# A change to a kernel

A Trainium2 kernel in raw Bass. Each change is traced through the code before it is run; then its result is given, and at the end why.

## The inputs

From the reference program:

~~~python
D_MODEL = 1024
BATCH = 1
SEQ = 256
DEPTH = 2
GRID_W = 64
CTX_LEN = 256
D_MIX = 1024
HEAD_DIM = 64
EPS = 1e-6
A_GROUPS = 4
A_WIDTH = A_GROUPS * HEAD_DIM
CHUNK = 128
B_HEADS = 8
B_KV_HEADS = 2
B_GROUP = B_HEADS // B_KV_HEADS
B_WIDTH = B_HEADS * HEAD_DIM
B_KV_WIDTH = B_KV_HEADS * HEAD_DIM
Q_BLOCK = 128
ATTN_SCALE = HEAD_DIM ** -0.5
ROPE_THETA = 10000.0
HALF_ROT = HEAD_DIM // 2
ROPE_FREQS = HALF_ROT // 2
C_HEADS = 4
C_WIDTH = C_HEADS * HEAD_DIM
M_CHUNK = 128
F_BIAS_LO = 3.0
F_BIAS_HI = 6.0
SPLIT_SIZES = (A_WIDTH, A_WIDTH, A_WIDTH,
               B_WIDTH, B_KV_WIDTH, B_KV_WIDTH, B_WIDTH,
               C_WIDTH, C_WIDTH, C_WIDTH, C_WIDTH, C_WIDTH, 4 * C_HEADS)
D_IN = 3 * A_WIDTH + 2 * B_WIDTH + 2 * B_KV_WIDTH + 5 * C_WIDTH + 4 * C_HEADS
N_MIXERS = 4
N_HEADS = D_MODEL // HEAD_DIM
RMS_EPS = 1e-6
NEG_INF = -1e30
ATTN_QBLOCK = 128
MOBA_BLOCK = 256
MOBA_TOPK = 3
MOBA_QCHUNK = 32
MLA_HEADS = N_HEADS
MLA_Q_LORA = 3 * D_MODEL // 8
def setup_inputs(seed=0):
    out = dict(first_inputs(seed))
    for name, value in second_inputs(seed + 1).items():
        if name != "x":
            out[name + "_2"] = value
    return out
def setup_inputs(seed=0):
    import zlib
    import numpy as np
    out = dict(_drawn_inputs(seed))
    spreads = {}
    factors = {'b_ada': 4.994,
     'g_norm': 6.622,
     'b_s': 8.0,
     'g_q': 8.0,
     'g_k': 8.0,
     'g_head': 8.0,
     'norm_mix_2': 5.507,
     'norm_final_2': 2.846,
     'b_q_norm_2': 8.0,
     'b_kv_norm_2': 8.0,
     'ffn_conv_b_2': 3.706}
    for name, (base, spread) in spreads.items():
        noise = np.random.default_rng([zlib.crc32(name.encode()), seed]).standard_normal(out[name].shape)
        drawn = base * np.exp(spread * noise) if base else spread * noise
        out[name] = jnp.asarray(drawn.astype(out[name].dtype))
    for name, factor in factors.items():
        out[name] = (out[name] * factor).astype(out[name].dtype)
    return out
~~~

## The kernel

This version passes the check below. Parts that the changes do not touch are left out, as marked.

~~~python
from contextlib import ExitStack
import numpy as np
import concourse.bass as bass
from concourse import mybir
F32 = mybir.dt.float32
F32R = mybir.dt.float32r
ALU = mybir.AluOpType
ACT = mybir.ActivationFunctionType
AXX = mybir.AxisListType.X
P = 128
D = 1024
KD = D // P
SEQ, CTX = 256, 256
# ... lines 14 to 28 left out
    at = 0
    for name, n in (("b_ada", 48), ("g_norm", 16), ("g_final", 8), ("norm_mix", 16), ("norm_ffn", 16),
                    ("norm_final", 8), ("q_norm", 3), ("kv_norm", 2), ("g_head", 4), ("conv_b", 44),
                    ("conv_w", 132), ("cond", 16), ("g_qk", 4)):
        VEC[name] = at
        at += n
    return at
NVEC = _vec_layout()
CON = {}
def _con_layout():
# ... lines 39 to 45 stand in the diff
    return at
NCON = _con_layout()
def shape_constants():
    c = np.zeros((P, NCON), np.float32)
    def put(name, a, rows=slice(0, P)):
        lo, hi = CON[name]
        c[rows, lo:hi] = a
    i, j = np.arange(P)[:, None], np.arange(P)[None, :]
    put("ident", (i == j))
    put("cond_rows", (i % 32 == j)[:, 0:2])
    put("blk", (i // 64 == j // 64))
    put("low", np.where(j <= i, 0, NEG))
    put("up", np.where(j >= i, 0, NEG))
    put("low01", j <= i)
    row = np.arange(P)
    gate_row, max_row = row % 64 < 16, (row % 64 >= 32) & (row % 64 < 48)
    used = (gate_row | max_row)[:, None]
    put("chunk_of", used & (row[:, None] % 16 // 4 == np.arange(4)))
    put("head_of", used & (row[:, None] % 4 == np.array(HEAD_ORDER)))
    put("row_gate", gate_row[:, None])
    put("row_one", max_row[:, None])
    put("row_sign", (gate_row.astype(np.float32) - max_row)[:, None])
    put("up01", j >= i)
    def rot(half):
# ... lines 70 to 76 stand in the diff
    put("duprot", np.concatenate([np.take(r16, 64 * kv + np.arange(P) % 64, axis=1) for kv in range(2)], 1))
    t = np.arange(SEQ)
    f16 = (np.float32(THETA) ** (-np.arange(16, dtype=np.float32) / 16)).astype(np.float32)
    d = np.arange(P) % 64
    pos = np.where(d[:, None] < 32, t[None] // GRID_W, t[None] % GRID_W).astype(np.float32)
    ang = pos * f16[d % 16][:, None]
    put("cos1", np.cos(ang))
    put("sin1", np.sin(ang))
# ... lines 85 to 91 stand in the diff
    put("sinm", np.sin(ang))
    return c
ADA, IN, OUT, QKV, WO_A, LAT, UQ, UKV, WO_B, FFN_ORDER = 12, 13, 4, 12, 4, 3, 3, 2, 4, 33
def ffn_order():
    order = [("gate", 0), ("up", 0)]
    for c in range(NF):
        if c + 1 < NF:
            order += [("gate", c + 1), ("up", c + 1)]
# ... lines 100 to 103 left out
IN_NAMES = (("ck", "bkv", "cv", "bq0", "bq1", "cq", "au", "av", "az", "bz0", "bz1", "cz", "co"),
# ... lines 105 to 122 left out
    def raises(self, key, by=1):
        sem = self.sem(key[0])
        self.value[key[0]] += by
        assert key not in self.reached, key
        self.reached[key] = self.value[key[0]]
        return sem, by
    def when(self, key):
        return self.sem(key[0]), 1 if self.known is None else self.known[key]
    def due(self, eng, *keys):
        points = []
        for key in keys:
            while not isinstance(key, list) and key in self.alias:
                key = self.alias[key]
            if isinstance(key, list):
                points += self.due(eng, *key)
            elif key is not None:
                sem, value = self.when(key)
                who = (str(eng.engine), key[0])
                if self.seen.get(who, 0) < value:
                    self.seen[who] = value
                    points.append((sem, value))
        return points
class Use:
    def __init__(self, mem, name, n, fill, free, before):
        self.mem, self.empty = mem, before
        kind = name.rstrip("0123456789")
        self.full = (f"{kind}_filled_by_{fill}", name, n)
        self.read = {who: (f"{kind}_read_by_{who}", name, n) for who in free}
        self.freed = list(self.read.values())
class Buffer:
    def __init__(self, name, mem):
        self.name, self.mem, self.n, self.before = name, mem, 0, []
    def take(self, fill, free):
        u = Use(self.mem, self.name, self.n, fill, free, self.before)
        self.n += 1
        self.before = u.freed
        return u
# ... lines 160 to 162 left out
    def take(self, fill, free=("dve",)):
        self.n += 1
        return self.buffers[(self.n - 1) % len(self.buffers)].take(fill, free)
# ... lines 166 to 171 left out
class Piece:
    pass
def program(nc, known, stream, vecs, con, x_in, gate_w, gate_b, b_s, w_s, last_gain, out):
    with ExitStack() as ctx:
        sg = Signals(nc, ctx, known)
        raises, when, due, alias = sg.raises, sg.when, sg.due, sg.alias
# ... lines 178 to 188 left out
        PROJ = sb("PROJ", [P, 21 * T])
# ... lines 190 to 222 left out
        def con_(name):
            return C[:, CON[name][0]:CON[name][1]]
# ... lines 225 to 230 left out
        def spread(ap, n, to):
            return ap.unsqueeze(2).broadcast_to([ap.shape[0], n, to])
        def factor(i):
            return flat(KDUP[:])[:, SEQ * i:SEQ * (i + 1)]
# ... lines 235 to 237 left out
        ident = con_("ident")
# ... lines 239 to 249 left out
        SPARE = Ring("spare", [PROJ[:, 6144 + 512 * i:6656 + 512 * i] for i in range(4)])
# ... lines 251 to 256 left out
        class Chunk:
            pass
        in_ring = []
        def take(n, split=True, at=None):
            got = []
            for j in range(n):
                c = Chunk()
                c.i = len(chunks)
                if at is None:
                    r = len(in_ring) % RAW
                    c.raw = raw[r]
                    c.loaded = (f"raw{r}_loaded", c.i)
                    c.before = in_ring[-RAW] if len(in_ring) >= RAW else None
                    in_ring.append(c)
                else:
                    c.raw = at[j]
                    c.loaded = (f"borrowed{c.i}_loaded", c.i)
                    c.before = None
                c.used = None
                c.split = split
                if split:
                    c.s = len(split_list)
                    c.w = (whi[c.s % SPLIT], wlo[c.s % SPLIT])
                    c.hi = [("weight_hi_made", c.s, h) for h in range(2)]
                    c.lo = [("weight_lo_made", c.s, h) for h in range(2)]
                    split_list.append(c)
                chunks.append(c)
                got.append(c)
            return got
# ... lines 286 to 316 left out
        def keep_clock(e, bank, n, *after):
            for point in due(e, ("ones_set",), *after):
                e.wait_ge(*point)
            for _ in range(n):
# ... lines 321 to 331 left out
        class AdaPair:
            def __init__(self, l, i, cs, room):
                self.l, self.i, self.cs, self.room = l, i, cs, room
                for c in cs:
                    c.used = ("ada_chunk_used", c.i)
            def take(self, ring, copied_by="dve"):
                self.row, self.turned = ring.take("pe", (copied_by,)), ring.take("pe", ("dve",))
            def multiply(self, e, n):
                c, row = self.cs[n], self.row
# ... lines 341 to 348 left out
            def copy_rows(self, e, who="dve"):
                for point in due(e, self.cs[0].used, self.cs[1].used):
                    e.wait_ge(*point)
                copy_out(who, self.room, self.row.mem[:]).then_inc(*raises(self.row.read[who]))
            def turn(self, e):
                for point in due(e, self.row.freed, self.turned.empty, ("ident_loaded",)):
                    e.wait_ge(*point)
                for j, src in enumerate((2, 3, 0, 1) if self.i < 4 else range(4)):
                    mm = nc.tensor.matmul(self.turned.mem[:, 2 * j:2 * j + 2], self.room[:, P * src:P * (src + 1)],
                                          con_("cond_rows"), start=True, stop=True, skip_group_check=True)
# ... lines 359 to 382 left out
        class AdaBeside:
# ... lines 384 to 386 left out
            def take_step(self, n):
                if n % 2 == 0 and n // 2 < len(self.pairs):
                    self.pairs[n // 2].take(self.ring)
            def split_first(self, e, who):
                pass
            def pe_step(self, e, n):
                if n % 2 == 0 and n > 0:
                    self.pairs[n // 2 - 1].turn(e)
                if n < 2 * len(self.pairs):
                    self.pairs[n // 2].multiply(e, n % 2)
            def step(self, e, who, n):
                if who == "dve":
                    if n % 2 == 0 and n > 0:
                        self.pairs[n // 2 - 1].add_bias(e)
                    if n % 2:
                        self.pairs[n // 2].copy_rows(e)
                split = split_hi if who == "act" else split_lo
                if n == self.steps - 2:
                    split(e, self.after.s + 0.5)
# ... lines 406 to 549 left out
        def norm(name, src, nk, n, width, ready, gain, shift=None, dst=0, op_free=None, in_place=False,
                 gain_ready=None):
# ... lines 552 to 715 left out
        def scaled_operand(name, src, nk, gain, ready, op_free, lo, dst=0, summed=None, gain_ready=None, given_by=None):
# ... lines 717 to 860 left out
        def fm_jobs(c, n, who, evict, first_token=0, order=range(KD)):
# ... lines 862 to 868 left out
        def tm_parts(c, lo, n, tts, at=0, first_token=0):
# ... lines 870 to 875 left out
        def copy_out(who, ins_out, ins_in, func=ACT.Copy, scale=1.0):
# ... lines 877 to 879 left out
        def projections(l, op_block, chunks_in):
            n = T if l == 0 else SEQ
            cs = dict(zip(IN_NAMES[l], chunks_in))
# ... lines 883 to 987 left out
        class HeadNorms:
# ... lines 989 to 1003 left out
            def scale(self, b):
                l, (at, m, g, ready), st = self.l, self.blocks[b], stage(f"qk{self.l}_scale")
                t, tot = self.t[b], self.ring.take("pe", ("act",))
                def pe(e):
                    for point in due(e, t.full, tot.empty, ("constants_loaded",)):
                        e.wait_ge(*point)
                    nc.tensor.matmul(tot.mem[:, 0:m], con_("blk"), t.mem[:, 0:m], start=True, stop=True).then_inc(
# ... lines 1011 to 1028 left out
            def rotate_keys(self):
# ... lines 1030 to 1033 left out
                def pe(e):
                    kn = proj(KB)[:, 0, :]
                    for kv in range(2):
# ... lines 1037 to 1039 left out
                        nc.tensor.matmul(turned[kv].mem[:, 0:SEQ], con_("duprot")[:, half], kn[:, 0:SEQ], start=True,
                                         stop=True).then_inc(*raises(turned[kv].full))
                        nc.tensor.matmul(plain[kv].mem[:], con_("dup")[:, half], kn, start=True, stop=True).then_inc(
                            *raises(plain[kv].full))
                def dve(e):
                    for kv in range(2):
                        tv = t.mem[:, SEQ * kv:SEQ * (kv + 1)]
                        for point in due(e, turned[kv].full):
                            e.wait_ge(*point)
                        nc.vector.tensor_tensor(tv, turned[kv].mem[:, 0:SEQ], con_("sin1"), ALU.mult).then_inc(
# ... lines 1050 to 1057 left out
                        nc.vector.tensor_tensor(KDUP[:, kv, 0:SEQ], KDUP[:, kv, 0:SEQ], tv, ALU.add).then_inc(
                            *(raises(t.read["dve"]) if kv else tick("dve")))
                st.pe, st.dve = pe, dve
            def rotate(self, b):
                l, (at, m, g, ready), st, t = self.l, self.blocks[b], stage(f"q{self.l}_rotate"), self.t[b]
                turned = self.ring.take("pe", ("dve",))
                x = proj(at)[:, 0, 0:SEQ]
                self.q_ready[b] = t.freed
                def pe(e):
                    for point in due(e, ("head_scaled", l, b), turned.empty):
                        e.wait_ge(*point)
                    nc.tensor.matmul(turned.mem[:, 0:SEQ], con_("rot16"), x, start=True, stop=True).then_inc(
                        *raises(turned.full))
                def dve(e):
                    for point in due(e, turned.full):
                        e.wait_ge(*point)
                    nc.vector.tensor_tensor(t.mem[:, 0:SEQ], turned.mem[:, 0:SEQ], con_("sin1"), ALU.mult).then_inc(
                        *raises(turned.read["dve"]))
                    nc.vector.tensor_tensor(x, x, con_("cos1"), ALU.mult).then_inc(*tick("dve"))
                    for point in due(e, turned.freed):
                        e.wait_ge(*point)
                    e.wait_ge(*ticked("dve"))
                    nc.vector.tensor_tensor(x, x, t.mem[:, 0:SEQ], ALU.add).then_inc(*raises(t.read["dve"]))
                st.pe, st.dve = pe, dve
        GAIN_ROW, ROWS = PROJ[:, 0:D], [PROJ[:, D + 512 * i:D + 512 * (i + 1)] for i in range(4)]
        MASK = [GWH[:, i].rearrange("p k n -> p (k n)") for i in range(2)]
        class CausalPairs:
# ... lines 1085 to 1089 left out
            def take_step(self, n):
                what, p = n
                if what == "score":
                    self.S[p] = [b.take("pe", ("act",)) for b in banks[2:4]]
                    self.E[p] = [b.take("act", ("pe",)) for b in tile.buffers[2 * (p % 4):2 * (p % 4) + 2]]
                    self.E[p][0].freed[:] = [self.E[p][1].read["pe"]]
                if what == "turn":
                    self.T[p] = [b.take("pe", (self.turned_by,)) for b in banks[4:6]]
                    self.full[p] = [(f"turned_by_{self.turned_by}", self.name, p)]
                    for r in range(2):
                        self.T[p][r].freed[:] = self.full[p]
                if what == "weigh":
                    self.O[p] = ORBANK.take("pe", ("act", "dve"))
            def block(self, k):
                return self.O[k].freed
            def pe_step(self, e, n):
# ... lines 1106 to 1145 left out
            def step(self, e, who, n):
                (self.act_step if who == "act" else self.dve_step)(e, *n)
# ... lines 1148 to 1196 left out
            def pool_step(self, e, n):
                what, p = n
                if what == "norm":
                    for point in due(e, ("sum_inverted", self.name, p)):
                        e.wait_ge(*point)
                    for r in range(2):
                        for b, (at, n) in enumerate(((0, P), (P, SEQ))):
                            x, i = self.E[p][r].mem[:, at:at + n], 2 * b + r
                            nc.gpsimd.tensor_tensor(x, x, STAT[:, p, 1, i:i + 1].broadcast_to([P, n]), ALU.mult).then_inc(
                                *raises(("p_normed", self.name, p, r) if b else ("p_part_normed", self.name, p, r)))
        class HeadPairs:
# ... lines 1208 to 1214 left out
            def take_step(self, j):
                if j < self.n:
                    self.S.append([r.take("pe", ("act",)) for r in self.rings])
                    self.E.append([tile.take("act", ("pe",)) for _ in range(2)])
                if self.lag <= j < self.n + self.lag:
                    i = j - self.lag
                    self.T.append([r.take("pe", (who,)) for r, who in zip(PAIR_TURNED, ("dve", "act"))])
                    self.O.append(self.last_outs.get(i, OPAIR).take("pe", ("dve",)))
                    e, t = self.E[i], self.T[i]
                    self.full.append([(f"turned_by_{who}", self.name, i) for who in ("dve", "act")])
                    e[0].freed[:] = [e[1].read["pe"]]
                    for r in range(2):
                        t[r].freed[:] = [self.full[i][r]]
# ... lines 1228 to 1238 left out
            def turn(self, e, j):
# ... lines 1240 to 1257 left out
            def pe_step(self, e, j):
                if j < self.n:
                    self.scores(e, j)
                if self.lag <= j < self.n + self.lag:
                    self.turn(e, j - self.lag)
# ... lines 1263 to 1294 left out
            def pool_step(self, e, j):
                n = self.blocks[j][3] * P
                for point in due(e, ("sum_inverted", self.name, j)):
                    e.wait_ge(*point)
                for r in range(2):
                    x = self.E[j][r].mem[:, 0:n]
                    nc.gpsimd.tensor_tensor(x, x, STAT[:, j % 8, 1, r:r + 1].broadcast_to([P, n]),
                                            ALU.mult).then_inc(*raises(("p_normed", self.name, j, r)))
# ... lines 1303 to 1314 left out
            def step(self, e, who, j):
                if who == "act":
                    if j < self.n:
                        self.exps(e, j)
                    if self.lag <= j < self.n + self.lag:
                        self.take_turned(e, "act", j - self.lag)
                    return
                if j < self.n:
                    self.maxima(e, j)
                if self.inverted < j <= self.n:
                    self.invert(e, j - 1)
                if self.lag <= j < self.n + self.lag:
                    self.take_turned(e, "dve", j - self.lag)
# ... lines 1328 to 1447 left out
        class Recurrent:
# ... lines 1449 to 1533 left out
            def running_maxima(self):
# ... lines 1535 to 1541 left out
                def dve(e):
# ... lines 1543 to 1557 left out
                    nc.vector.tensor_tensor(self.L.mem[:].rearrange("p (t s) -> p t s", s=P),
                                            self.S1.unsqueeze(1).broadcast_to([P, TT, P]),
                                            spread(con_("chunk_of"), TT, P), ALU.mult).then_inc(*raises(self.L.full))
# ... lines 1561 to 1605 left out
            def row_maxima(self):
# ... lines 1607 to 1614 left out
                def dve(e):
# ... lines 1616 to 1624 left out
                    nc.vector.tensor_tensor(self.Z.mem[:].rearrange("p (h t) -> p h t", t=P),
                                            self.S2.unsqueeze(1).broadcast_to([P, 4, P]),
                                            spread(con_("head_of"), 4, P), ALU.mult).then_inc(*raises(self.Z.full))
# ... lines 1628 to 1701 left out
            def begin(self, tt):
# ... lines 1703 to 1734 left out
                def dve(e):
                    for d, mask in ((0, "up"), (1, "low")):
                        for point in due(e, u.D[d].full, u.e[d].empty, ("constants_loaded",)):
                            e.wait_ge(*point)
                        nc.vector.tensor_tensor(u.e[d].mem[:].rearrange("p (h t) -> p h t", t=P),
                                                u.D[d].mem[:].rearrange("p (h t) -> p h t", t=P),
                                                con_(mask).unsqueeze(1).broadcast_to([P, 4, P]), ALU.add).then_inc(
# ... lines 1742 to 1762 left out
            def finish(self, tt):
                st, l, u = stage(f"chunk{self.l}_finish"), self.l, self.units[tt]
                A = [banks[2 + r].take("pe", ("dve",)) for r in range(2)]
# ... lines 1766 to 1773 left out
                def pe(e):
# ... lines 1775 to 1784 left out
                    mm.then_inc(*raises(A[1].full))
                def dve(e):
# ... lines 1787 to 1793 left out
                    for r in range(2):
                        w = weight(0, r).unsqueeze(3).broadcast_to([P, 2, 2, HD])
# ... lines 1796 to 1800 left out
                    for r in range(2):
                        nc.vector.tensor_tensor(DEN[:, r], DEN[:, r],
                                                v(A[r])[:, :, HD].rearrange("p (d j) -> p d j", j=2),
                                                ALU.add).then_inc(*tick("dve"))
                    for r in range(2):
                        nc.vector.tensor_tensor(X4[:, r], X4[:, r], v(A[r])[:, :, 0:HD], ALU.add).then_inc(
                            *raises(A[r].read["dve"]))
                    for point in due(e, A[1].freed):
# ... lines 1809 to 1824 left out
        class RecurrentOut:
# ... lines 1826 to 1832 left out
            def square(self):
                st, l, n, ng = stage(f"recurrent{self.l}_square"), self.l, self.n, self.ng
                self.sq = [large.take("act", ("dve",)) for _ in range(2)]
# ... lines 1836 to 1868 left out
            def turn(self):
                st, l = stage(f"recurrent{self.l}_turn"), self.l
                self.bank = [self.ring.take("pe", ("dve",)) for _ in range(2)]
# ... lines 1872 to 1912 left out
        def w_out_product(l, cs, op_block, gate):
            n = T if l == 0 else SEQ
            jobs = []
            for i, c in enumerate(cs):
# ... lines 1917 to 1929 left out
            s.limit = cs[-1].s + 3
            return s
        def added(name, cs, op_block, lo):
            jobs = []
            for i, c in enumerate(cs):
# ... lines 1935 to 1939 left out
            s.limit = cs[-1].s + 3
            return s
        class Parts:
            def __init__(self, product):
                self.product = product
            def take_step(self, n):
                pass
            def pe_step(self, e, n):
                i, ks = n
                if ks is not None:
                    self.product.fill_part(e, self.product.jobs[i], ks)
            def step(self, e, who, n):
                i, ks = n
                if ks is None:
                    self.product.empty_bank(e, who, self.product.jobs[i])
            def pool_step(self, e, n):
                pass
        class Jobs:
            def __init__(self, product, apart=False):
                self.product, self.apart = product, apart
            def take_step(self, n):
                pass
            def pe_step(self, e, n):
                what, i = n
                if what == "fill":
                    self.product.fill_bank(e, self.product.jobs[i])
                if what == "together":
                    for k in range(KD):
                        for j in i:
                            self.product.fill_part(e, self.product.jobs[j], (k,))
            def step(self, e, who, n):
                what, i = n
                if what == who:
                    self.product.empty_bank(e, who, self.product.jobs[i], ahead=who == "act" or not self.apart)
                if what == "low" and who == "dve":
                    self.product.split_next(e, who, self.product.jobs[i])
            def pool_step(self, e, n):
                pass
        def in_turn(s, plan, first):
            for what, n in plan:
                what.take_step(n)
            def pe(e):
                for what, n in plan:
                    what.pe_step(e, n)
            def act(e):
                first.split_first(e, "act")
                for what, n in plan:
                    what.step(e, "act", n)
            def dve(e):
                first.split_first(e, "dve")
                for what, n in plan:
                    what.step(e, "dve", n)
            def pool(e):
                for what, n in plan:
                    what.pool_step(e, n)
            s.pe, s.act, s.dve, s.pool = pe, act, dve, pool
        QKV_ORDER = ("q0", "k0", "v0", "q1", "k1", "q2", "k2", "q3", "k3", "v1", "v2", "v3")
        def moba_qkv(op_block, columns_ready, lo):
# ... lines 1998 to 2000 left out
            for name, c in zip(QKV_ORDER, take(QKV)):
                i = 4 * "qkv".index(name[0]) + int(name[1])
# ... lines 2003 to 2018 left out
            s.pair = [jobs[s.at[f"{c}{g}"]].u.freed for c in "qk" for g in range(4)]
            s.v_ready = [jobs[s.at[f"v{g}"]].u.freed for g in range(4)]
            s.qk, s.v = view, values
            return s
        def rotate(name, n_groups, group, nb, lhsT, cos, sin, ready, tables_ready=None):
            s = Piece()
            bank, t = {}, {}
            cs = [x.unsqueeze(1).broadcast_to([x.shape[0], nb, SEQ]) for x in (cos, sin)]
            s.ready = [[(f"{name}_rotated", i)] for i in range(n_groups)]
            def blocks_of(m):
                return m[:, 0:nb * SEQ].rearrange("p (a b) -> p a b", b=SEQ)
            def take_step(n):
                what, i = n
                if what == "turn":
                    bank[i] = ORBANK.take("pe", ("dve",))
                    t[i] = SPARE.take("dve", ("dve",))
                    alias[(f"{name}_rotated", i)] = t[i].read["dve"]
            def pe_step(e, n):
                what, i = n
                if what == "turn":
                    for point in due(e, ready(i), bank[i].empty):
                        e.wait_ge(*point)
                    nc.tensor.matmul(blocks_of(bank[i].mem), lhsT, group(i), start=True,
                                     stop=True).then_inc(*raises(bank[i].full))
            def step(e, who, n):
                what, i = n
                if who == "act":
                    return
                tv = blocks_of(t[i].mem)
                if what == "turn":
                    for point in due(e, bank[i].full, t[i].empty, tables_ready):
                        e.wait_ge(*point)
                    nc.vector.tensor_tensor(tv, blocks_of(bank[i].mem), cs[1], ALU.mult).then_inc(
                        *raises(bank[i].read["dve"]))
                else:
                    for point in due(e, bank[i].freed, (f"{name}_times_cos", i)):
                        e.wait_ge(*point)
                    nc.vector.tensor_tensor(group(i), group(i), tv, ALU.add).then_inc(*raises(t[i].read["dve"]))
            def pool_step(e, n):
                what, i = n
                if what == "turn":
                    for point in due(e, bank[i].full, tables_ready):
                        e.wait_ge(*point)
                    nc.gpsimd.tensor_tensor(group(i), group(i), cs[0], ALU.mult).then_inc(
                        *raises((f"{name}_times_cos", i)))
# ... lines 2064 to 2069 stand in the diff
                                     lo, summed=total, given_by=wo)
            op_block = operand.block
            r = factor(0)
            HH = [OPH[:, 2 * i:2 * i + 2, hidden:hidden + SEQ] for i in range(2)]
            HL = [OPL[:, 2 * i:2 * i + 2, hidden:hidden + SEQ] for i in range(2)]
            s = stage(f"ffn{l}")
            order = [(what, c, take(1)[0]) for what, c in ffn_order()]
            first = order[0][2]
            by = {(what, c): ch for what, c, ch in order}
# ... lines 2079 to 2091 left out
            rr = r.unsqueeze(1).broadcast_to([P, 2, SEQ])
# ... lines 2093 to 2262 left out
        def mla_q(which, factor_ready):
            jobs, at = [], sum(UQ_BLOCKS[:which.start])
            nbs = UQ_BLOCKS[which]
            for c, nb in zip(take(len(nbs)), nbs):
                for a in range(0, nb, 2):
# ... lines 2268 to 2271 left out
                    def evict(e, u, at=at, m=m):
                        for point in due(e, factor_ready):
                            e.wait_ge(*point)
                        nc.vector.scalar_tensor_tensor(
                            QN[:, at:at + m, :], u.mem[:, 0:m * SEQ].rearrange("p (a b) -> p a b", b=SEQ), 96 ** -0.5,
                            factor(3).unsqueeze(1).broadcast_to([P, m, SEQ]), ALU.mult,
# ... lines 2278 to 2281 left out
        def mla_k(factor_ready):
            c, = take(1)
            jobs = []
            for a in range(0, 8, 2):
                parts = [(c, lambda m, j=j: m[:, j * SEQ:(j + 1) * SEQ], 2,
                          lambda k, b=a + j: (cols(c, k, b * P, P, 1024), op(3 + k, 0, SEQ))) for j in range(2)]
                def evict(e, u, a=a):
                    for point in due(e, factor_ready):
                        e.wait_ge(*point)
                    rr = factor(2).unsqueeze(1).broadcast_to([P, 2, SEQ])
# ... lines 2292 to 2309 left out
        def mla_shared_key(ready, factor_ready):
            s = Piece()
# ... lines 2312 to 2314 left out
            def pe(e):
                for point in due(e, ready, bank.empty):
                    e.wait_ge(*point)
                nc.tensor.matmul(bank.mem[:, 0:SEQ], con_("rot16"), kr, start=True, stop=True).then_inc(
                    *raises(bank.full))
            def dve(e):
                for point in due(e, bank.full, t.empty):
                    e.wait_ge(*point)
                nc.vector.tensor_tensor(t.mem[:, 0:SEQ], bank.mem[:, 0:SEQ], con_("sinm"), ALU.mult).then_inc(
                    *raises(bank.read["dve"]))
            def pool(e):
                for point in due(e, bank.freed):
                    e.wait_ge(*point)
                nc.gpsimd.tensor_tensor(kr, kr, con_("cosm"), ALU.mult).then_inc(*tick("pool"))
# ... lines 2329 to 2332 left out
                nc.gpsimd.tensor_tensor(kr, kr, factor(0), ALU.mult).then_inc(*raises(("shared_key_given",)))
# ... lines 2334 to 2339 left out
        for i, at in enumerate(((None, area[0]), (area[1], area[2]), (area[3], area[4]), (None, None))):
# ... lines 2341 to 2346 left out
        for l in range(2):
# ... lines 2348 to 2398 left out
            else:
# ... lines 2400 to 2429 left out
                hn.rotate(0)
# ... lines 2431 to 2437 left out
            for tt in order:
# ... lines 2439 to 2441 left out
                if b:
                    hn.rotate(b - 1)
# ... lines 2444 to 2451 left out
            hn.rotate(3)
            mo = RecurrentOut(l, pr, rc.last)
            mo.square()
            if l == 0:
# ... lines 2456 to 2460 left out
                mo.turn()
# ... lines 2462 to 2469 left out
            else:
# ... lines 2471 to 2473 left out
                between = {0: lambda: (job("co_0"), gm.mix(), mo.turn(), mo.join_gates(), at.invert_first(), gm.gate()), 1: mo.gate,
                           4: lambda: weights_ahead(wo_chunks[0].s + 1)}
            kinds = ((0, 0, 4), (SEQ, 2, 2)) if l == 0 else ((0, 0, 4),)
            blocks = [(p, q0 + qt * P, kb0, nkb) for p in range(4) for q0, kb0, nkb in kinds for qt in range(2)]
# ... lines 2478 to 2481 left out
            y_keys = [[] for _ in range(8)]
# ... lines 2483 to 2518 left out
            for j, (p, *_) in enumerate(blocks):
# ... lines 2520 to 2527 left out
        def plain_norm(name, gains, k0, ready, op_free, in_place=False):
            return norm(name, x_block, KD, SEQ, D, ready, lambda v, k: vec(gains, k0 + k), op_free=op_free,
                        in_place=in_place)
        low, high = 0, SEQ
        class Extra:
            def __init__(self, pes, acts, dves, pools={}):
                self.pes, self.acts, self.dves, self.pools = pes, acts, dves, pools
            def take_step(self, n):
                pass
            def pe_step(self, e, n):
                if n in self.pes:
                    self.pes[n](e)
            def step(self, e, who, n):
                todo = self.acts if who == "act" else self.dves
                if n in todo:
                    todo[n](e)
            def pool_step(self, e, n):
                if n in self.pools:
                    self.pools[n](e)
# ... lines 2547 to 2605 left out
        def first_final_act(e):
            for i, name in enumerate(("ident", "low")):
                nc.scalar.activation(MASK[i], con_(name), ACT.Copy).then_inc(
# ... lines 2609 to 2611 left out
        def first_final_dve(e):
            pass
        normalised_stage("first_final", op0, first_final_act, first_final_dve, lambda e: (sum1.pool(e), sum2.pool(e)))
        qkv = moba_qkv(op0.block, [("moba_columns",)], high)
        alias[("moba_columns",)] = fbank.read["dve"]
        def mix0_act(e):
            inverse_root(e, "first_final", factor(0), sum1.tot.mem[:, 0:SEQ], 1.0 / D, sum1.full, sum1.tot.read["act"])
            inverse_root(e, "norm_mix0", factor(1), factor(1), 1.0 / D, sum2.tot.read["dve"], ("mix0_log",))
        def mix0_dve(e):
            r = factor(1)
            for point in due(e, ("factor_made", "first_final"), sum2.full):
                e.wait_ge(*point)
            nc.vector.tensor_tensor(r, factor(0), factor(0), ALU.mult).then_inc(*raises(("mix0_squared",)))
# ... lines 2625 to 2629 left out
            nc.vector.tensor_tensor(r, r, factor(0), ALU.mult).then_inc(*raises(("mix0_factor",)))
            e.wait_ge(*when(("mix0_factor",)))
            nc.vector.tensor_tensor(factor(2), con_("cos2"), factor(1), ALU.mult).then_inc(*raises(("moba_cos",)))
            nc.vector.tensor_tensor(factor(3), con_("sin2"), factor(1), ALU.mult).then_inc(*raises(("moba_sin",)))
        def x_normed(e):
            for k in range(KD):
                for point in due(e, op0.block(k), sum1.sq[k // 2].full, sum2.sq[k // 2].full, ("factor_made", "first_final")):
                    e.wait_ge(*point)
                x = x_block(k)
                nc.vector.scalar_tensor_tensor(x, x, vec("g_final", k), factor(0), ALU.mult,
                                               ALU.mult).then_inc(*raises(("x_normed", k)))
# ... lines 2641 to 2648 stand in the diff
                         lambda p: [rt.ready[p // 2], rt.ready[4 + p // 2]], lambda p: qkv.v_ready[p // 2],
                         "act", "dve", low)
        moba = stage("moba")
# ... lines 2652 to 2669 stand in the diff
                W(0, range(4, 5)), W(1, range(0, 2)), t_(7), w_(6), W(0, range(5, 6)), W(1, range(2, 4)), w_(7),
                W(0, range(6, 8)), W(0, None), W(1, range(4, 8)), W(1, None)]
        in_turn(moba, [item for items in plan for item in items], qkv)
        ff = ffn(0, wo, qkv.used, high, low)
        sumx = PairedSquares("norm_mix1", ("act", "dve"))
        op1 = scaled_operand("norm_mix1", x_block, KD, lambda k: vec("norm_mix", KD + k), ff.block, ff.operand_used,
                             high, summed=sumx, given_by=ff)
        normalised_stage("norm_mix1", op1, lambda e: None, lambda e: None, sumx.pool)
# ... lines 2678 to 2686 left out
        def mix1_act(e):
            inverse_root(e, "norm_mix1", factor(0), sumx.tot.mem[:, 0:SEQ], 1.0 / D, sumx.full, sumx.tot.read["act"])
        def mix1_dve(e):
            for point in due(e, sumx.tot.read["act"]):
                e.wait_ge(*point)
            nc.vector.tensor_scalar(factor(1), sumx.tot.mem[:, 0:SEQ], EPS / D, EPS * EPS, ALU.mult,
# ... lines 2693 to 2705 left out
        def latent_dve(total, out):
            def dve(e):
# ... lines 2708 to 2710 left out
                nc.vector.scalar_tensor_tensor(out, total.tot.mem[:, 0:SEQ], 1.0 / width, factor(1), ALU.mult,
# ... lines 2712 to 2718 left out
        mix1 = Extra({KVC: lambda e: turn_factor("mla", fbank2, factor(2), e, ("factor_made", "kv_norm")),
                      QF: lambda e: sumq.add(e, range(3)), KEY: key.pe, SX: sumx.add,
                      KVS: lambda e: sumkv.add(e, range(2))},
                     {X1: mix1_act, KVF: latent_act(sumkv, factor(2)), QF: latent_act(sumq, factor(3)),
                      A0: made[0][0], A1: made[1][0], A2: made[2][0]},
                     {X1: mix1_dve, KVF: latent_dve(sumkv, factor(2)),
                      KVC: lambda e: take_columns("mla", fbank2, 2, e), QF: latent_dve(sumq, factor(3)), KEY: key.dve,
# ... lines 2726 to 2741 left out
        rq = rotate("mla_rotate", 4, lambda i: QN[:, block_of[f"r{i}"]:block_of[f"r{i}"] + 1, :], 1, con_("rot16"),
                    con_("cosm"), con_("sinm"), lambda i: given[f"r{i}"])
        rows, few_rows = lambda r: slice(64 * r, 64 * r + 64), lambda p, r: slice(64 * (p % 2) + 32 * r,
                                                                                 64 * (p % 2) + 32 * r + 32)
        at = CausalPairs("mla", [lambda p, r: (QN[rows(r), block_of[f"n{p}"], :], KN[rows(r), p, :]),
                                 lambda p, r: (QN[few_rows(p, r), block_of[f"r{p // 2}"], :], lat(5)[few_rows(p, r)])],
                         lambda b, h: V3[:, b, h * HD:(h + 1) * HD],
                         lambda p: [given[f"n{p}"], rq.ready[p // 2], mk[p // 2].u.freed, ("shared_key_given",)],
                         lambda p: [mv[2 * (p // 4) + t].u.freed for t in range(2)], "dve", "pe", high)
# ... lines 2751 to 2754 left out
        L, (J, K, V_) = (lambda i: full(Jobs(la), i)), (
            lambda i, name=name: full(Jobs(mj, True), MLA_ORDER.index(f"{name}{i}")) for name in "QKV")
        Ra, Rb = (lambda i, what=what: [(rq, (what, i))] for what in ("turn", "add"))
        M = lambda i: [(mix1, i)]
        Z = lambda name: [(Jobs(mj, True), ("low", MLA_ORDER.index(name)))]
        sc, mx, ex, n_, tu, tk, we, ou = (lambda p, what=what: [(at, (what, p))] for what in (
            "score", "max", "exp", "norm", "turn", "turned", "weigh", "out"))
        W = lambda i, ks: [(beside, (i, ks))]
        plan = [[(Jobs(la), ("together", (0, 1)))], M(SX), L(0)[1:], M(A0), L(1)[1:], M(A1), M(X1), L(2)[:1], M(KVS), M(KVF), L(2)[1:], M(A2), K(0), M(KVC), M(QF), M(KEY), J(0), Ra(0), K(1),
                Rb(0), J(1),
                sc(0), mx(0), ex(0), K(2), Ra(1), K(3), Rb(1), n_(0), J(2), Z("K3"),
                sc(1), mx(1), ex(1), J(3), n_(1), Z("Q2"),
                sc(2), mx(2), ex(2), tu(0), tk(0), Ra(2), V_(0), n_(2), Rb(2), V_(1),
                sc(3), mx(3), ex(3), tu(1), tk(1), J(4), n_(3), we(0), ou(0), V_(2),
                sc(4), mx(4), ex(4), tu(2), tk(2), J(5), Z("Q5"), n_(4), we(1), ou(1), Ra(3), V_(3),
                sc(5), mx(5), Rb(3), ex(5), tu(3), tk(3), J(6), Z("V3"), n_(5), we(2), ou(2),
                sc(6), mx(6), ex(6), tu(4), tk(4), W(0, range(0, 2)), n_(6), Z("Q6"), we(3), ou(3), W(0, range(2, 3)),
                sc(7), mx(7), ex(7), tu(5), tk(5), W(1, range(0, 2)), n_(7), we(4), ou(4), W(0, range(3, 4)),
# ... lines 2773 to 2775 left out
        plan = [item for items in plan for item in items]
        in_turn(mla, plan, la)
# ... lines 2778 to 2782 left out
        def _(sp):
# ... lines 2784 to 2816 left out
        def _(pe):
# ... lines 2818 to 2821 left out
        def _(act):
# ... lines 2823 to 2826 left out
        def _(dve):
# ... lines 2828 to 2831 left out
        def _(pool):
# ... lines 2833 to 2845 left out
def lay_out(i):
# ... lines 2847 to 2866 left out
    qkv = a["a_w_qkv_2"][0]
    n = QKV // 3
    qkv_order = [n * "qkv".index(name[0]) + int(name[1]) for name in
                 ("q0", "k0", "v0", "q1", "k1", "q2", "k2", "q3", "k3", "v1", "v2", "v3")]
    s += [blocks(qkv, 256)[qkv_order], blocks(a["a_w_o_2"][0], 256)]
# ... lines 2872 to 2874 left out
        return np.stack([part[what][c] for what, c in ffn_order()])
# ... lines 2876 to 2900 left out
    return {
# ... lines 2902 to 2906 left out
        "gate_b": np.broadcast_to(a["b_gates"][None], (P, 2, 16)),
        "b_s": np.broadcast_to(b_s, (2, 2, 2, HD, P)).reshape(2, 2, P, P).transpose(2, 0, 1, 3),
        "w_s": a["w_s"].transpose(0, 3, 1, 2),
        "last_gain": np.broadcast_to(a["norm_final_2"], (P, D)),
# ... lines 2911 to 2920 left out
~~~

## The check

Each version is built for the chip and then run in the instruction-level simulator with its race detector on. The run must end, and the outputs must be finite and agree with the reference within bounds. A version can fail by a data race, a semaphore race, a deadlock, NaN or inf, wrong values, a read of memory that it has not written, or a refusal by the build. The simulator fills memory that was never written with NaN and refuses most reads of bytes that still belong to an earlier tile. The race detector takes semaphore waits and drains, with what follows from them, as order. Queue order serves between TensorE's matmuls and transposes, except in the row-tile case below; on another engine it does not order a compute instruction's write after an earlier compute instruction's read, whatever the distance. It also counts as data races, when nothing orders them, two engines on one PSUM bank and 32-partition quadrant, reads included; two matmuls from different row tiles of one tiling mode into one bank and quadrant; and two Pool instructions in which different Q7 cores both read or both write the same 16 partitions, the cores being counted from each operand's start partition. A wait on an engine's compute instruction covers its earlier compute instructions. Most reads of SBUF or PSUM bytes last written under another tensor's name are refused, padding included.

## Change 1, to the kernel above

~~~diff
--- before.py
+++ after.py
@@ -39,7 +39,7 @@
     at = 0
     for name, n in (("ident", 128), ("cond_rows", 2), ("blk", 128), ("low", 128), ("up", 128), ("low01", 128), ("up01", 128), ("chunk_of", 4), ("head_of", 4),
                     ("row_gate", 1), ("row_one", 1), ("row_sign", 1),
-                    ("rot16", 128), ("rot32", 128), ("dup", 256), ("duprot", 256),
+                    ("rot16", 128), ("dup", 256), ("duprot", 256),
                     ("cos1", 256), ("sin1", 256), ("cos2", 256), ("sin2", 256), ("cosm", 256), ("sinm", 256)):
         CON[name] = (at, at + n)
         at += n
@@ -70,7 +70,6 @@
         first = (j % (2 * half)) < half
         return np.where(first & (i == j + half), -1.0, 0.0) + np.where(~first & (i == j - half), 1.0, 0.0)
     put("rot16", rot(16))
-    put("rot32", rot(32))
     dup = [(i == 64 * kv + j % 64).astype(np.float32) for kv in range(2)]
     put("dup", np.concatenate(dup, 1))
     r16 = rot(16).astype(np.float32)
@@ -85,7 +84,7 @@
     inv = (np.float32(THETA) ** (-np.arange(0, 64, 2, dtype=np.float32) / 64)).astype(np.float32)
     ang = t[None].astype(np.float32) * inv[np.arange(P) % 32][:, None]
     put("cos2", np.cos(ang))
-    put("sin2", np.sin(ang))
+    put("sin2", np.where(d[:, None] < 32, -1.0, 1.0) * np.sin(ang))
     inv = (np.float32(THETA) ** (-np.arange(0, 32, 2, dtype=np.float32) / 32)).astype(np.float32)
     ang = t[None].astype(np.float32) * inv[np.arange(P) % 16][:, None]
     put("cosm", np.cos(ang))
@@ -2064,6 +2063,48 @@
             s.pool_step = pool_step
             s.take_step, s.pe_step, s.step = take_step, pe_step, step
             return s
+        def swap_by_dma(name, n_groups, group, cos, sin, ready, tables_ready):
+            s = Piece()
+            t = [SPARE.take("dma", ("dve",)) for _ in range(n_groups)]
+            cs = [x.unsqueeze(1).broadcast_to([P, 2, SEQ]) for x in (cos, sin)]
+            s.ready = [t[i].freed for i in range(n_groups)]
+            def swapped(i):
+                return [(f"{name}{i}_swapped", h) for h in range(4)]
+            def blocks_of(m):
+                return m.rearrange("p (a b) -> p a b", b=SEQ)
+            def take_step(n):
+                pass
+            def pe_step(e, n):
+                pass
+            def step(e, who, n):
+                what, i = n
+                if what == "swap" and who == "act":
+                    for point in due(e, ready(i), t[i].empty):
+                        e.wait_ge(*point)
+                    for h in range(4):
+                        e.dma_start(blocks_of(t[i].mem)[32 * h:32 * h + 32], group(i)[32 * (h ^ 1):32 * (h ^ 1) + 32]).then_inc(
+                            *raises(swapped(i)[h], 16))
+                if who == "act":
+                    return
+                tv = blocks_of(t[i].mem)
+                if what == "turn":
+                    for point in due(e, swapped(i)[3], tables_ready):
+                        e.wait_ge(*point)
+                    nc.vector.tensor_tensor(tv, tv, cs[1], ALU.mult).then_inc(*raises((f"{name}_times_sin", i)))
+                if what == "add":
+                    for point in due(e, (f"{name}_times_sin", i), (f"{name}_times_cos", i)):
+                        e.wait_ge(*point)
+                    nc.vector.tensor_tensor(group(i), group(i), tv, ALU.add).then_inc(*raises(t[i].read["dve"]))
+            def pool_step(e, n):
+                what, i = n
+                if what == "turn":
+                    for point in due(e, swapped(i)[3], tables_ready):
+                        e.wait_ge(*point)
+                    nc.gpsimd.tensor_tensor(group(i), group(i), cs[0], ALU.mult).then_inc(
+                        *raises((f"{name}_times_cos", i)))
+            s.pool_step = pool_step
+            s.take_step, s.pe_step, s.step = take_step, pe_step, step
+            return s
         def ffn(l, wo, op_free, lo, hidden):
             total = PairedSquares(f"ffn{l}")
             operand = scaled_operand(f"ffn{l}", x_block, KD, lambda k: vec("norm_ffn", KD * l + k), wo.block, op_free,
@@ -2641,8 +2682,8 @@
         mix0 = Extra({0: lambda e: (sum1.add(e), sum2.add(e)),
                       1: lambda e: turn_factor("moba", fbank, factor(1), e, ("mix0_factor",))},
                      {0: mix0_act}, {0: mix0_dve, 1: lambda e: take_columns("moba", fbank, 0, e), 2: x_normed})
-        rt = rotate("moba_rotate", 8, lambda i: qkv.qk[:, 2 * i:2 * i + 2, :], 2, con_("rot32"), factor(2), factor(3),
-                    lambda i: qkv.pair[i], [("moba_cos",), ("moba_sin",)])
+        rt = swap_by_dma("moba", 8, lambda i: qkv.qk[:, 2 * i:2 * i + 2, :], factor(2), factor(3),
+                         lambda i: qkv.pair[i], [("moba_cos",), ("moba_sin",)])
         rows = lambda r: slice(64 * r, 64 * r + 64)
         at = CausalPairs("moba", [lambda p, r: (qkv.qk[rows(r), p, :], qkv.qk[rows(r), 8 + p, :])],
                          lambda b, h: qkv.v[:, b, h * HD:(h + 1) * HD],
@@ -2652,18 +2693,18 @@
         wo = added("moba_out", take(WO_A), at.block, low)
         wo.begun, beside, qkv_jobs = 2, Parts(wo), Jobs(qkv)
         F, A, V_ = (lambda name, what=what: [(qkv_jobs, (what, qkv.at[name]))] for what in ("fill", "act", "dve"))
-        Ra, Rb = (lambda i, what=what: [(rt, (what, i))] for what in ("turn", "add"))
+        Rs, Ra, Rb = (lambda i, what=what: [(rt, (what, i))] for what in ("swap", "turn", "add"))
         s_, n_, t_, w_ = (lambda p, names=names: [(at, (what, p)) for what in names] for names in
                           (("score", "max", "exp"), ("norm",), ("turn", "turned"), ("weigh", "out")))
         W = lambda i, ks: [(beside, (i, ks))]
-        plan = [[(qkv_jobs, ("together", (qkv.at["q0"], qkv.at["k0"])))], A("q0"), V_("q0"), A("k0"), V_("k0"),
+        plan = [[(qkv_jobs, ("together", (qkv.at["q0"], qkv.at["k0"])))], A("q0"), Rs(0), V_("q0"), A("k0"), Rs(4), V_("k0"),
                 [(mix0, 0)], F("v0"), [(mix0, 1)], A("v0"), Ra(0), Ra(4), Rb(0), Rb(4), V_("v0"), [(mix0, 2)],
-                F("q1"), A("q1"), s_(0), V_("q1"), n_(0),
-                F("k1"), A("k1"), s_(1), V_("k1"), n_(1),
-                F("q2"), A("q2"), Ra(1), Ra(5), t_(0), Rb(1), Rb(5), V_("q2"),
-                F("k2"), w_(0), A("k2"), s_(2), t_(1), V_("k2"), n_(2),
-                F("q3"), w_(1), A("q3"), s_(3), Ra(2), Ra(6), Rb(2), Rb(6), V_("q3"), t_(2), n_(3),
-                F("k3"), A("k3"), s_(4), t_(3), V_("k3"), n_(4),
+                F("q1"), A("q1"), Rs(1), s_(0), V_("q1"), n_(0),
+                F("k1"), A("k1"), Rs(5), s_(1), V_("k1"), n_(1),
+                F("q2"), A("q2"), Rs(2), Ra(1), Ra(5), t_(0), Rb(1), Rb(5), V_("q2"),
+                F("k2"), w_(0), A("k2"), Rs(6), s_(2), t_(1), V_("k2"), n_(2),
+                F("q3"), w_(1), A("q3"), Rs(3), s_(3), Ra(2), Ra(6), Rb(2), Rb(6), V_("q3"), t_(2), n_(3),
+                F("k3"), A("k3"), Rs(7), s_(4), t_(3), V_("k3"), n_(4),
                 F("v1"), A("v1"), s_(5), Ra(3), Ra(7), t_(4), Rb(3), Rb(7), V_("v1"), n_(5),
                 F("v2"), w_(2), w_(3), A("v2"), s_(6), t_(5), V_("v2"), n_(6),
                 F("v3"), w_(4), A("v3"), s_(7), V_("v3"), n_(7), W(0, range(0, 4)), t_(6), w_(5),
~~~

### Trace

1. The hunks, in order.
 - `_con_layout`: the `rot32` columns (128) leave `CON`, so later constants move down.
 - `shape_constants`: `put("rot32", ...)` goes.
 - `shape_constants`: `sin2` takes a sign, -1 where `d < 32`.
 - New `swap_by_dma`: eight `SPARE` takes at construction, semaphores `moba0_swapped` to `moba7_swapped` and `moba_times_sin`, four DMAs per group from ACT, products on DVE and Pool.
 - `rt` becomes `swap_by_dma("moba", 8, ...)`, without the PE product or `ORBANK`.
 - `plan`: `Rs(i)` entries are added: `Rs(0)`, `Rs(4)` before `(mix0, 0)`, the others later.

2. Constants. Does anything still name `rot32`? Its only printed use was the old `rt` call, which the diff replaces. The other columns are found through `CON[name]`, so the shift is uniform. The table shrinks by 512 bytes per partition.

3. Sign of the swap. The old product gave out[j] = sum over i of R[i, j]·x[i]. With half 32 and j < 32, i = j + 32 has -1; for j from 32 to 63, i = j - 32 has +1. The DMA for h = 0 writes partitions 0..31 from 32·(0^1) = 32..63; h = 1 writes 32..63 from 0..31; h = 2 and 3 swap 64..95 with 96..127. `d = np.arange(P) % 64` is assigned above, and the new `sin2` is negated exactly for the first half of each head. `factor(3)` is `con_("sin2")` times a per-token factor, so it carries the sign. The arithmetic agrees with the old rotation.

4. The DMAs and their semaphore. Each destination is `[32, 2, 256]` in a `[P, 512]` spare slot, and the source has the same shape in `qkv.qk`. Partitions are in dim 0 on both sides, and ACT is an HWDGE issuer. The four completions raise one semaphore to 16, 32, 48, 64, and consumers wait for `swapped(i)[3]`, which is 64. Could 64 be met before one DMA has landed? The Trainium skill says a DMA's increments total 16, some posted early and the rest when data has landed. Four DMAs give at most 64 in all, so 64 needs every increment. Nothing waits at 16, 32 or 48 in the printed code.

5. In-place update against the DMA's read. Pool's `group(i) *= cs[0]` waits for `swapped(i)[3]`, so the source has been read by then. DVE's add waits for both `moba_times_sin` and `moba_times_cos`. On these accesses the order holds.

6. Slots. `SPARE` is a ring of 4: `self.buffers[(self.n - 1) % len(self.buffers)]`. The comprehension takes i = 0..7 consecutively. Whatever the ring count was on entry, t[0] and t[4] share a buffer, as do t[1] and t[5], t[2] and t[6], t[3] and t[7]. `Buffer.take` passes `self.before`, then sets `self.before = u.freed`. So `t[4].empty` is `t[0].freed`, the key `spare_read_by_dve` of t[0]. The old `rotate` took slots inside `take_step`, in plan order 0, 4, 1, 5, so groups 0 and 4 had different buffers. Is the new pairing harmless given the order of the `Rs` entries?

7. ACT's stream by hand, first trips, from the plan:
 - `("together", ...)`: no ACT eviction.
 - `A("q0")`: evicts q0.
 - `Rs(0)`: `due(e, ready(0), t[0].empty)`, four DMAs.
 - `A("k0")`: evicts k0.
 - `Rs(4)`: `due(e, ready(4), t[4].empty)`, so ACT waits for t[0]'s read by DVE.
 - `(mix0, 0)`: `mix0_act`, which calls `inverse_root(e, "first_final", ...)`.
 The wait in `Rs(4)` precedes `mix0_act` on the same queue.

8. Who raises t[0]'s read? Only the `"add"` branch: `nc.vector.tensor_tensor(group(i), group(i), tv, ALU.add).then_inc(*raises(t[i].read["dve"]))` with i = 0, plan entry `Rb(0)`. It waits for `("moba_times_sin", 0)` and `("moba_times_cos", 0)`. The first comes from DVE's `Ra(0)` and the second from Pool's `Ra(0)`, and both wait on `tables_ready`, which is `moba_cos` and `moba_sin`.

9. Who raises those? `mix0_dve`, in `factor(2), con_("cos2"), factor(1)` and its neighbour. Its first wait is `due(e, ("factor_made", "first_final"), sum2.full)`. The body of `inverse_root` is left out, but the printed call for `"first_final"` is in `mix0_act`, an ACT function. `mix0_dve` also begins with `factor(0)`, that call's output. So the tables depend on ACT reaching `(mix0, 0)`.

10. Could the wait be dropped by `seen`? `due` skips a point only if ACT has already waited for at least that value of `spare_read_by_dve`. Before `Rs(4)`, the ACT waits on this semaphore can concern only earlier spare uses, such as `t[0].empty`, whose reads come before t[0]'s. The value for t[0]'s own read is higher, so the wait is emitted. Does the shared counter reach that value by other raises? It counts raises on DVE, and t[0]'s value is fixed by its place in DVE's order, at `Rb(0)`. Later raises come after it on DVE. Nothing else supplies it.

11. Cycle. ACT at `Rs(4)` waits for DVE's `Rb(0)`. `Rb(0)` needs `Ra(0)`. `Ra(0)` needs `moba_cos` and `moba_sin` from `mix0_dve`. `mix0_dve` needs `factor_made` for `first_final`, from ACT's `mix0_act`, placed after `Rs(4)`. An engine's sequencer does not pass a blocked wait to issue a later instruction of its own queue, so no schedule breaks this.

12. Remaining pairs. `Rs(5)` waits for `Rb(1)`, which DVE reaches after `s_(1)`, while ACT's `exp` for `s_(1)` stands after `Rs(5)`; the DVE lines that would close that cycle are left out. `Rs(6)` waits for `Rb(2)`, which needs `Ra(2)` and so `swapped(2)`, issued earlier by `Rs(2)`; DVE reaches `Rb(2)` only after `s_(3)`, while ACT's `exp` of `s_(2)` and `s_(3)` follows `Rs(6)`. These look similar and are not needed for the finding.

13. Does something fail sooner? Up to the block, ACT has issued only legal DMAs into a slot whose earlier readers it awaited, after `ready(0)`. No wrong value or unordered access is met there. The semaphore total cannot be formed from the printed lines; seven or so net additions are a small risk. The forecast is that ACT stops at `Rs(4)`, with DVE and Pool waiting behind it, whether the build or the simulator reports it.

Verdict before the run: it deadlocks (chance of passing: 3 in 100).

### Result

The version deadlocked.

~~~text
DeadlockException: Deadlock detected!
simulate(): machine quiescent with 9 timeline(s) still parked — deadlock:
  Core 0: ACT waits for DVE, DVE waits for ACT.
  Core 0: ACT is stuck at I-9532 (DMACopy, kernel.py:2085): spare_read_by_dve (Sem165) is 0 and must be >= 1. DVE I-11788 (TensorTensor, kernel.py:2097) would add 1, but comes 11 instructions after I-11769, where DVE is stuck; 11 more instructions would add to it.
  Core 0: DVE is stuck at I-11769 (EventSemaphore, just before kernel.py:2665): factor_made (Sem171) is 0 and must be >= 1. ACT I-9539 (Activation, kernel.py:714) would add 1, but comes 5 instructions after I-9532, where ACT is stuck; 6 more instructions would add to it.
  Core 0: SP is stuck at I-229 (EventSemaphore, just before kernel.py:2835): weight_lo_made (Sem115) is 78 and must be >= 79. DVE I-11794 (TensorTensor, kernel.py:309) would add 1, but comes 15 instructions after I-11769, where DVE is stuck; 177 more instructions would add to it.
  Core 0: PL is stuck at I-13205 (EventSemaphore, just before kernel.py:2103): moba_cos (Sem234) is 0 and must be >= 1. DVE I-11776 (TensorTensor, kernel.py:2673) would add 1, but comes 4 instructions after I-11769, where DVE is stuck.
  Core 0: PE is stuck at I-3972 (Matmult, kernel.py:748): mix0_factor (Sem164) is 0 and must be >= 1. DVE I-11774 (TensorTensor, kernel.py:2671) would add 1, but comes 3 instructions after I-11769, where DVE is stuck.
~~~

## Trying a fix

Steps 6 and 11 found this: ACT I-9532 is the first DMA of `Rs(4)`, wanting `spare_read_by_dve` 1 from I-11788, the `Rb(0)` add, while DVE waits for `factor_made` 1 from ACT I-9539. The eight takes must follow the plan's order 0, 4, 1, 5, 2, 6, 3, 7.

~~~diff
--- before.py
+++ after.py
@@ -2066,5 +2066,5 @@
         def swap_by_dma(name, n_groups, group, cos, sin, ready, tables_ready):
             s = Piece()
-            t = [SPARE.take("dma", ("dve",)) for _ in range(n_groups)]
+            t = {i: SPARE.take("dma", ("dve",)) for h in range(n_groups // 2) for i in (h, h + n_groups // 2)}
             cs = [x.unsqueeze(1).broadcast_to([P, 2, SEQ]) for x in (cos, sin)]
             s.ready = [t[i].freed for i in range(n_groups)]
~~~

Groups 0, 4, 1 and 5 now get four different slots. `Rs(2)`, `Rs(6)`, `Rs(3)` and `Rs(7)` wait for `Rb(0)`, `Rb(4)`, `Rb(1)` and `Rb(5)`, each in an earlier plan row, so the cycle goes. Space and counts stay the same. The left-out evictions are the main risk: a q or k bank emptied by DVE could hold ACT before its `exp`. Early writes into `PROJ` are a smaller one. Chance of passing: 77 in 100.

The patched version passed the check.

The pass confirms that the slot order was the fault and that the left-out evictions do not hold ACT; the patched version was not run on a chip. That I-9532 belongs to `Rs(4)` follows from the printed lines: it is a swap DMA that waits for the first add to `spare_read_by_dve`, which is t[0]'s read at `Rb(0)`, and among the swap DMAs' waits only `t[4].empty` names that read. The takes need not follow exactly the plan's order: 0, 1, 4, 5, 2, 3, 6, 7 gives the same pairs. The patch cures the fault, adds no order beyond slot reuse and gives up no part of the change. Taking the slots in `take_step`, at the `"swap"` entries, would be another place.

## Why change 1 failed

The deciding rule, from the code and the message, is that a queue cannot pass its own blocked wait. Before the change, `rotate` took its slots in `take_step`, in plan order, so groups 0 and 4 had different buffers. A chip would hang too: the waits are in the program, and the Trainium skill's page on debugging hangs names unsatisfiable semaphore waits as a cause.

The trace in hindsight. The forecast before the run was right, and steps 6 to 11 decided it.

Step 13 is false in "seven or so net additions". Eight `moba{i}_swapped` names, `moba_times_sin` and `moba_times_cos` make ten; `moba_rotate_times_cos` goes, so the net is nine. It did not affect the outcome.

Step 9 rested on the left-out body of `inverse_root`; the message settles it, since an ACT activation raises `factor_made`. Step 12 left the later pairs open. They rested on left-out DVE lines, and no run tested them, because the patched version does not have those pairings.

To carry over. When slot takes move from the plan's steps to one place at construction, work out which uses share a ring buffer, and check for each waiting engine that the freeing instruction does not depend on work queued behind the wait.
